# Placement of the GLA decay sums for heads 2 and 3 in the vector engine's mixer stream

A Trainium2 kernel in raw Bass, reviewed for correctness before it was run.

## The reference

~~~python
import math
import jax, jax.numpy as jnp
from jax import lax
import numpy as np
D_MODEL = 1024
BATCH = 1
SEQ = 512
DEPTH = 2
DEC_BATCH = 8
DEC_SEQ = 8
PAST_LEN = 4096
PAGE_SIZE = 128
N_MIXERS = 2
N_HEADS = 4
DK = D_MODEL // 8
DV = D_MODEL // 4
QK_W = N_HEADS * DK
V_W = N_HEADS * DV
CONV_W = 4
GATE_RANK = 16
GLA_NORMALIZER = 16.0
D_FF = ((8 * D_MODEL // 3 + 255) // 256) * 256
MLSTM_CHUNK = 64
GLA_CHUNK = 32
N_MLSTM = (DEPTH + 1) // 2
N_GLA = DEPTH // 2
EPS = 1e-6
kernel_name = 'hybrid_mlstm_gla_macaron_step'
def rmsnorm(x, w):
    xf = x.astype(jnp.float32)
    y = xf * lax.rsqrt(jnp.mean(xf * xf, axis=-1, keepdims=True) + EPS)
    return (y * w.astype(jnp.float32)).astype(x.dtype)
def swiglu(x, w_gate, w_up, w_down):
    return (jax.nn.silu(x @ w_gate) * (x @ w_up)) @ w_down
def causal_conv(u, buf, w, b):
    T = u.shape[1]
    full = jnp.concatenate([buf.astype(u.dtype), u], axis=1)
    y = sum(full[:, j:j + T] * w[j] for j in range(CONV_W)) + b
    return y, full[:, -(CONV_W - 1):]
def to_chunks(a, L):
    B, T = a.shape[:2]
    return jnp.moveaxis(a.reshape((B, T // L, L) + a.shape[2:]), 1, 0)
def from_chunks(a):
    n, B, L = a.shape[:3]
    return jnp.moveaxis(a, 0, 1).reshape((B, n * L) + a.shape[3:])
def mlstm_scan(q, k, v, ig, lf, C0, n0, m0):
    T = q.shape[1]
    L = math.gcd(T, MLSTM_CHUNK)
    causal = jnp.tril(jnp.ones((L, L), dtype=bool))
    f32 = jnp.float32
    def step(carry, xs):
        C, n, m = carry
        qc, kc, vc, ic, fc = xs
        b = jnp.cumsum(fc, axis=1)
        a = b + m[:, None, :]
        Dm = b[:, :, None, :] - b[:, None, :, :] + ic[:, None, :, :]
        Dm = jnp.where(causal[None, :, :, None], Dm, -jnp.inf)
        mt = jnp.maximum(a, jnp.max(Dm, axis=2))
        w_inter = jnp.exp(a - mt)
        qk = jnp.einsum('bthk,bshk->btsh', qc, kc) * jnp.exp(Dm - mt[:, :, None, :])
        num = jnp.einsum('btsh,bshv->bthv', qk, vc) + w_inter[..., None] * jnp.einsum('bthk,bhkv->bthv', qc, C)
        den = jnp.sum(qk, axis=2) + w_inter * jnp.einsum('bthk,bhk->bth', qc, n)
        h = num / jnp.maximum(jnp.abs(den), jnp.exp(-mt))[..., None]
        bL = b[:, -1]
        g = bL[:, None, :] - b + ic
        m_new = jnp.maximum(bL + m, jnp.max(g, axis=1))
        sc_prev = jnp.exp(bL + m - m_new)
        sc = jnp.exp(g - m_new[:, None, :])
        C_new = sc_prev[..., None, None] * C + jnp.einsum('bsh,bshk,bshv->bhkv', sc, kc, vc)
        n_new = sc_prev[..., None] * n + jnp.einsum('bsh,bshk->bhk', sc, kc)
        return (C_new, n_new, m_new), h
    xs = tuple(to_chunks(a.astype(f32), L) for a in (q, k, v, ig, lf))
    (C, n, m), hs = lax.scan(step, (C0.astype(f32), n0.astype(f32), m0.astype(f32)), xs)
    return from_chunks(hs), C, n, m
def gla_scan(q, k, v, la, S0):
    T = q.shape[1]
    L = math.gcd(T, GLA_CHUNK)
    causal = jnp.tril(jnp.ones((L, L), dtype=bool))
    f32 = jnp.float32
    def step(S, xs):
        qc, kc, vc, lc = xs
        b = jnp.cumsum(lc, axis=1)
        diff = b[:, :, None] - b[:, None, :]
        decay = jnp.exp(jnp.where(causal[None, :, :, None, None], diff, -jnp.inf))
        att = jnp.einsum('bthk,bshk,btshk->btsh', qc, kc, decay)
        o = jnp.einsum('btsh,bshv->bthv', att, vc) + jnp.einsum('bthk,bhkv->bthv', qc * jnp.exp(b), S)
        bL = b[:, -1]
        S_new = jnp.exp(bL)[..., None] * S + jnp.einsum('bshk,bshv->bhkv', kc * jnp.exp(bL[:, None] - b), vc)
        return S_new, o
    xs = tuple(to_chunks(a.astype(f32), L) for a in (q, k, v, la))
    S, os_ = lax.scan(step, S0.astype(f32), xs)
    return from_chunks(os_), S
def mlstm_mixer(x, conv_buf, C, n, m, w_in, conv_w, conv_b, b_i, b_f, hnorm_w, w_out):
    B, T, _ = x.shape
    proj = x @ w_in
    s0 = 2 * QK_W
    qk_pre, v, o, ig, fg = jnp.split(proj, [s0, s0 + V_W, s0 + 2 * V_W, s0 + 2 * V_W + N_HEADS], axis=-1)
    qk, new_buf = causal_conv(qk_pre, conv_buf, conv_w, conv_b)
    q, k = jnp.split(jax.nn.silu(qk), 2, axis=-1)
    q = q.reshape(B, T, N_HEADS, DK)
    k = k.reshape(B, T, N_HEADS, DK) * (DK ** -0.5)
    v = v.reshape(B, T, N_HEADS, DV)
    ig = (ig + b_i).astype(jnp.float32)
    lf = jax.nn.log_sigmoid((fg + b_f).astype(jnp.float32))
    h, C_new, n_new, m_new = mlstm_scan(q, k, v, ig, lf, C, n, m)
    h = rmsnorm(h, hnorm_w.reshape(N_HEADS, DV)).reshape(B, T, V_W)
    y = ((h * jax.nn.sigmoid(o.astype(jnp.float32))).astype(x.dtype)) @ w_out
    return (y.astype(x.dtype), new_buf.astype(conv_buf.dtype), C_new.astype(C.dtype),
            n_new.astype(n.dtype), m_new.astype(m.dtype))
def gla_mixer(x, S, w_in, w_a2, b_a, hnorm_w, w_out):
    B, T, _ = x.shape
    proj = x @ w_in
    q, k, v, g, a_low = jnp.split(proj, [QK_W, 2 * QK_W, 2 * QK_W + V_W, 2 * QK_W + 2 * V_W], axis=-1)
    q = q.reshape(B, T, N_HEADS, DK) * (DK ** -0.5)
    k = k.reshape(B, T, N_HEADS, DK)
    v = v.reshape(B, T, N_HEADS, DV)
    la = jax.nn.log_sigmoid((a_low @ w_a2 + b_a).astype(jnp.float32)) / GLA_NORMALIZER
    la = la.reshape(B, T, N_HEADS, DK)
    o, S_new = gla_scan(q, k, v, la, S)
    o = rmsnorm(o, hnorm_w.reshape(N_HEADS, DV)).reshape(B, T, V_W)
    y = ((o * jax.nn.silu(g.astype(jnp.float32))).astype(x.dtype)) @ w_out
    return y.astype(x.dtype), S_new.astype(S.dtype)
def trunk(x, C_all, n_all, m_all, conv_all, S_all, norm_w, final_norm_w, ffn_w_gate, ffn_w_up, ffn_w_down,
          mlstm_w_in, mlstm_conv_w, mlstm_conv_b, mlstm_b_i, mlstm_b_f, mlstm_hnorm_w, mlstm_w_out,
          gla_w_in, gla_w_a2, gla_b_a, gla_hnorm_w, gla_w_out):
    new_C, new_n, new_m, new_conv, new_S = [], [], [], [], []
    for l in range(DEPTH):
        x = x + 0.5 * swiglu(rmsnorm(x, norm_w[l, 0]), ffn_w_gate[l, 0], ffn_w_up[l, 0], ffn_w_down[l, 0])
        h = rmsnorm(x, norm_w[l, 1])
        j = l // N_MIXERS
        if l % N_MIXERS == 0:
            y, buf, C, n, m = mlstm_mixer(h, conv_all[j], C_all[j], n_all[j], m_all[j], mlstm_w_in[j],
                                          mlstm_conv_w[j], mlstm_conv_b[j], mlstm_b_i[j], mlstm_b_f[j],
                                          mlstm_hnorm_w[j], mlstm_w_out[j])
            new_C.append(C); new_n.append(n); new_m.append(m); new_conv.append(buf)
        else:
            y, S = gla_mixer(h, S_all[j], gla_w_in[j], gla_w_a2[j], gla_b_a[j], gla_hnorm_w[j], gla_w_out[j])
            new_S.append(S)
        x = x + y
        x = x + 0.5 * swiglu(rmsnorm(x, norm_w[l, 2]), ffn_w_gate[l, 1], ffn_w_up[l, 1], ffn_w_down[l, 1])
    out = rmsnorm(x, final_norm_w)
    return (out, jnp.stack(new_C), jnp.stack(new_n), jnp.stack(new_m), jnp.stack(new_conv), jnp.stack(new_S))
def setup_inputs(seed: int = 0) -> dict:
    key = jax.random.key(seed)
    ks = jax.random.split(key, 24)
    nrm = lambda k, shape, s: jax.random.normal(k, shape, jnp.float32) * s
    mlstm_in_w = 2 * QK_W + 2 * V_W + 2 * N_HEADS
    gla_in_w = 2 * QK_W + 2 * V_W + GATE_RANK
    f_bias = jnp.linspace(3.0, 6.0, N_HEADS, dtype=jnp.float32)[None, :] + nrm(ks[15], (N_MLSTM, N_HEADS), 0.01)
    return {
        'x_prompt': nrm(ks[0], (BATCH, SEQ, D_MODEL), 1.0),
        'x_sample': nrm(ks[1], (DEC_BATCH, DEC_SEQ, D_MODEL), 1.0),
        'state_mlstm_C': nrm(ks[2], (N_MLSTM, DEC_BATCH, N_HEADS, DK, DV), 0.5),
        'state_mlstm_n': nrm(ks[3], (N_MLSTM, DEC_BATCH, N_HEADS, DK), 0.5),
        'state_mlstm_m': nrm(ks[4], (N_MLSTM, DEC_BATCH, N_HEADS), 0.5),
        'state_mlstm_conv': nrm(ks[5], (N_MLSTM, DEC_BATCH, CONV_W - 1, 2 * QK_W), 1.0),
        'state_gla_S': nrm(ks[6], (N_GLA, DEC_BATCH, N_HEADS, DK, DV), 0.5),
        'norm_w': 1.0 + nrm(ks[7], (DEPTH, 3, D_MODEL), 0.02),
        'final_norm_w': 1.0 + nrm(ks[8], (D_MODEL,), 0.02),
        'ffn_w_gate': nrm(ks[9], (DEPTH, 2, D_MODEL, D_FF), D_MODEL ** -0.5),
        'ffn_w_up': nrm(ks[10], (DEPTH, 2, D_MODEL, D_FF), D_MODEL ** -0.5),
        'ffn_w_down': nrm(ks[11], (DEPTH, 2, D_FF, D_MODEL), D_FF ** -0.5),
        'mlstm_w_in': nrm(ks[12], (N_MLSTM, D_MODEL, mlstm_in_w), D_MODEL ** -0.5),
        'mlstm_conv_w': nrm(ks[13], (N_MLSTM, CONV_W, 2 * QK_W), CONV_W ** -0.5),
        'mlstm_conv_b': nrm(ks[14], (N_MLSTM, 2 * QK_W), 0.01),
        'mlstm_b_i': nrm(ks[16], (N_MLSTM, N_HEADS), 0.1),
        'mlstm_b_f': f_bias,
        'mlstm_hnorm_w': 1.0 + nrm(ks[17], (N_MLSTM, V_W), 0.02),
        'mlstm_w_out': nrm(ks[18], (N_MLSTM, V_W, D_MODEL), V_W ** -0.5),
        'gla_w_in': nrm(ks[19], (N_GLA, D_MODEL, gla_in_w), D_MODEL ** -0.5),
        'gla_w_a2': nrm(ks[20], (N_GLA, GATE_RANK, QK_W), GATE_RANK ** -0.5),
        'gla_b_a': nrm(ks[21], (N_GLA, QK_W), 0.01),
        'gla_hnorm_w': 1.0 + nrm(ks[22], (N_GLA, V_W), 0.02),
        'gla_w_out': nrm(ks[23], (N_GLA, V_W, D_MODEL), V_W ** -0.5),
    }
def reference(x_prompt, x_sample, state_mlstm_C, state_mlstm_n, state_mlstm_m, state_mlstm_conv, state_gla_S,
              norm_w, final_norm_w, ffn_w_gate, ffn_w_up, ffn_w_down,
              mlstm_w_in, mlstm_conv_w, mlstm_conv_b, mlstm_b_i, mlstm_b_f, mlstm_hnorm_w, mlstm_w_out,
              gla_w_in, gla_w_a2, gla_b_a, gla_hnorm_w, gla_w_out):
    B = x_prompt.shape[0]
    C0 = jnp.zeros((N_MLSTM, B, N_HEADS, DK, DV), state_mlstm_C.dtype)
    n0 = jnp.zeros((N_MLSTM, B, N_HEADS, DK), state_mlstm_n.dtype)
    m0 = jnp.zeros((N_MLSTM, B, N_HEADS), state_mlstm_m.dtype)
    conv0 = jnp.zeros((N_MLSTM, B, CONV_W - 1, 2 * QK_W), state_mlstm_conv.dtype)
    S0 = jnp.zeros((N_GLA, B, N_HEADS, DK, DV), state_gla_S.dtype)
    y_prompt, C_p, n_p, m_p, conv_p, S_p = trunk(
        x_prompt, C0, n0, m0, conv0, S0, norm_w, final_norm_w, ffn_w_gate, ffn_w_up, ffn_w_down,
        mlstm_w_in, mlstm_conv_w, mlstm_conv_b, mlstm_b_i, mlstm_b_f, mlstm_hnorm_w, mlstm_w_out,
        gla_w_in, gla_w_a2, gla_b_a, gla_hnorm_w, gla_w_out)
    y_sample, C_s, n_s, m_s, conv_s, S_s = trunk(
        x_sample, state_mlstm_C, state_mlstm_n, state_mlstm_m, state_mlstm_conv, state_gla_S,
        norm_w, final_norm_w, ffn_w_gate, ffn_w_up, ffn_w_down,
        mlstm_w_in, mlstm_conv_w, mlstm_conv_b, mlstm_b_i, mlstm_b_f, mlstm_hnorm_w, mlstm_w_out,
        gla_w_in, gla_w_a2, gla_b_a, gla_hnorm_w, gla_w_out)
    return (y_prompt, y_sample, C_p, n_p, m_p, conv_p, S_p, C_s, n_s, m_s, conv_s, S_s)
_drawn_inputs = setup_inputs
def setup_inputs(seed=0):
    import zlib
    import numpy as np
    out = dict(_drawn_inputs(seed))
    spreads = {}
    factors = {'final_norm_w': 2.995, 'mlstm_hnorm_w': 3.27, 'gla_b_a': 8.0, 'gla_hnorm_w': 6.328}
    for name, (base, spread) in spreads.items():
        noise = np.random.default_rng([zlib.crc32(name.encode()), seed]).standard_normal(out[name].shape)
        drawn = base * np.exp(spread * noise) if base else spread * noise
        out[name] = __import__('jax').numpy.asarray(drawn.astype(out[name].dtype))
    for name, factor in factors.items():
        out[name] = (out[name] * factor).astype(out[name].dtype)
    return out
~~~

## The kernel before

This version deadlocked:

~~~text
DeadlockException: Deadlock detected!
simulate(): machine quiescent with 21 timeline(s) still parked — deadlock:
  core 0 I-1154: parked on SemWait { wait: SyncWait { sync_type: semaphore, id: 114, ant_name: Some("lo_done"), wait_mode: sem_ge_imm, wait_value: Some(249), wait_reg: None }, receive_overhead_ns: 0 }
  core 0 I-12984: parked on SemWait { wait: SyncWait { sync_type: semaphore, id: 178, ant_name: Some("dsum_ready"), wait_mode: sem_ge_imm, wait_value: Some(3), wait_reg: None }, receive_overhead_ns: 8 }
  core 0 I-12986: parked on DeviceAcquire { device: Engine { engine: Activation, component: WAIT_STAGE }, role: OTHER, parts: DeviceParts { mask: 65535, mode: 0 } }
  core 0 I-12988: parked on DeviceAcquire { device: Engine { engine: Activation, component: WAIT_STAGE }, role: OTHER, parts: DeviceParts { mask: 65535, mode: 0 } }
  core 0 I-12990: parked on DeviceAcquire { device: Engine { engine: Activation, component: WAIT_STAGE }, role: OTHER, parts: DeviceParts { mask: 65535, mode: 0 } }
  core 0 I-15483: parked on SemWait { wait: SyncWait { sync_type: semaphore, id: 113, ant_name: Some("hi_done"), wait_mode: sem_ge_imm, wait_value: Some(249), wait_reg: None }, receive_overhead_ns: 7 }
  core 0 I-15485: parked on DeviceAcquire { device: Engine { engine: DVE, component: WAIT_STAGE }, role: OTHER, parts: DeviceParts { mask: 65535, mode: 0 } }
[cut]
~~~

Parts that the change does not touch are left out, as marked.

~~~python
import concourse.bass as bass
from concourse import mybir
from contextlib import ExitStack
import numpy as np
D_MODEL = 1024
SEQ, DEC_BATCH, DEC_SEQ = 512, 8, 8
N_HEADS, DK, DV = 4, 128, 256
CONV_W = 4
GATE_RANK = 16
GLA_NORMALIZER = 16.0
D_FF = 2816
EPS = 1e-6
P = 128
SAMPLE = DEC_BATCH * DEC_SEQ
TOK = SAMPLE + SEQ
HALF_TOK = TOK // 2
KT_X = D_MODEL // P
GROUPS = ((0, 8), (8, 8), (16, 6))
N_CH = SEQ // P
TT = 1 + N_CH
TILE_AT = [0] + [SAMPLE + P * c for c in range(N_CH)]
CUT = SAMPLE + 2 * P
TAIL = CONV_W - 1
LEVELS = (1, 2, 4, 8, 16, 32, 64)
S_LEVELS = tuple(w for w in LEVELS if 2 * w <= DEC_SEQ)
NEG = -1e30
QK_SCALE = DK ** -0.5
D_MAX = 1e12
N_NORMS = 7
# ... lines 30 to 50 left out
PHASES, N_PAIRS = schedule()
# ... lines 52 to 71 left out
C_ID, C_ONE, C_CAUSAL, C_CAUSAL_S = 0, P, 2 * P, 3 * P
C_BATCH = C_CAUSAL_S + SAMPLE
C_RESET = C_BATCH + DEC_BATCH
C_DROP = C_RESET + TOK
C_PICK = C_DROP + SAMPLE
C_ALL = C_PICK + N_HEADS * P
G_COLS = 2 * N_HEADS + GATE_RANK
G_ALL = KT_X * G_COLS
G_PAD = G_ALL - GATE_RANK + P
O_AT = (0, 2, 4, 7)
V_AT = (1, 3, 5, 6)
MX_O, MX_V = (1, 4, 7, 12), (2, 5, 8, 10)
N_LEV = len(LEVELS) + 1
def program(nc, io):
    f32, f32r = mybir.dt.float32, mybir.dt.float32r
    ALU, ACT = mybir.AluOpType, mybir.ActivationFunctionType
    ctx = ExitStack()
    with ctx:
        def sb(name, shape, dt=f32):
            return ctx.enter_context(nc.sbuf_tensor(name, shape, dt))
        def sem(name):
            return ctx.enter_context(nc.semaphore(name))
# ... lines 94 to 98 left out
        h_hi = inner.enter_context(nc.sbuf_tensor("h_hi", [P, 8, TOK], f32r))
        h_lo = inner.enter_context(nc.sbuf_tensor("h_lo", [P, 8, TOK], f32r))
# ... lines 101 to 131 left out
        pre_p = inner.enter_context(nc.sbuf_tensor("pre_p", [P, TAIL + SEQ], f32))
        pre_s = inner.enter_context(nc.sbuf_tensor("pre_s", [P, DEC_BATCH, TAIL + DEC_SEQ], f32))
# ... lines 134 to 138 left out
        ps = ctx.enter_context(nc.psum_tensor("ps", [P, 8, 512], f32))
# ... lines 140 to 173 left out
        PIECES = ((0, CUT), (CUT, TOK))
# ... lines 175 to 202 left out
        N_CONST = len(io["small"]) - 1
        CONST_ALL = 16 * N_CONST
# ... lines 205 to 302 left out
        def _(pe):
# ... lines 304 to 325 left out
            XN = (lambda k: xn_hi[:, k, :], lambda k: xn_lo[:, k, :])
            Y = (lambda k: h_lo[:, k, :], lambda k: h_hi[:, k // 2 + N_HEADS * (k % 2), :])
# ... lines 328 to 447 left out
            NUM = ((3, 5), (6, 7))
# ... lines 449 to 775 left out
        def _(act):
# ... lines 777 to 874 left out
            def mlstm():
                R = slice(0, N_HEADS)
# ... lines 877 to 1001 left out
        def _(dve):
            V = nc.vector
# ... lines 1004 to 1168 left out
            def mlstm_gates():
                R = slice(0, N_HEADS)
# ... lines 1171 to 1242 left out
                                               ALU.mult, ALU.mult))
                dve.wait_ge(og_done, 4 * (u // N_HEADS + 1))
                V.tensor_tensor(T2(7), T2(7), og[:, 2 * h:2 * h + 2, :], ALU.mult).then_inc(y_ready, 1)
                dve.wait_ge(y_hi, u + 1)
                V.tensor_tensor(xn_lo[:, 2 * h:2 * h + 2, :], T2(7), xn_hi[:, 2 * h:2 * h + 2, :].bitcast(f32),
                                ALU.subtract).then_inc(y_lo, 1)
            def take_output(u):
                dve.wait_ge(num_done, u + 1)
                for d in range(2):
                    for j, (a, b) in enumerate(PIECES):
                        ins = V.tensor_copy(T(7 + d)[:, a:b], ps[:, ((3, 5), (6, 7))[d][j], 0:b - a])
                ins.then_inc(ht_ready, 1)
            def mlstm_head(h):
                u = h
                if h:
                    dve.wait_ge(state_out, 32 * u)
                dve.wait_ge(bc_done, u + 1)
                g_col = cols[:, :, h]
                V.scalar_tensor_tensor(att_s(3), ps[0:SAMPLE, 0, 0:SAMPLE], g_col[0:SAMPLE, 0:1], causal_s,
                                       ALU.add, ALU.add)
                for c in range(N_CH):
                    at = TILE_AT[1 + c] - PIECES[c // 2][0]
                    ins = V.scalar_tensor_tensor(T(3)[:, c * P:(c + 1) * P], ps[:, c // 2, at:at + P],
                                                 g_col[:, 1 + c:2 + c], causal, ALU.add, ALU.add)
                ins.then_inc(e_ready, 1)
                V.tensor_copy(decays[:, h, 0:DEC_BATCH], samples(ps[:, 2, :])[:, :, DEC_SEQ - 1])
                for j in range(2):
                    ends = [TILE_AT[1 + c] + P - 1 - PIECES[j][0] for c in (2 * j, 2 * j + 1)]
                    V.tensor_copy(decays[:, h, DEC_BATCH + 2 * j:DEC_BATCH + 2 * j + 2],
                                  ps[:, 2 + j, ends[0]:ends[1] + 1:P])
                V.tensor_tensor(T(0)[:, 0:CUT], qt[:, h, 0:CUT], ps[:, 2, 0:CUT], ALU.mult)
                V.tensor_tensor(T(0)[:, CUT:], qt[:, h, CUT:], ps[:, 3, 0:TOK - CUT], ALU.mult).then_inc(qw_ready, 1)
                dve.wait_ge(qw_ready, u + 1)
                dve.wait_ge(ktok_done, u + 1)
                sc = cols[:, :, N_HEADS + h]
                own(V.tensor_scalar(k_tok_s[:, :], ps[0:SAMPLE, 7, 0:DK], sc[0:SAMPLE, 0:1], None, ALU.mult))
                V.tensor_tensor(k_tok[:, :, :], ps[:, 6, :].rearrange("p (c n) -> p c n", n=DK), bcast(sc[:, 1:], DK),
                                ALU.mult)
                sample_keys().then_inc(ktok_ready, 1)
                dve.wait_ge(e_exp, u + 1)
                dve.wait_ge(scores_done, u + 1)
                V.tensor_tensor(att_s(4), att_s(3), ps[0:SAMPLE, 5, 0:SAMPLE], ALU.mult)
                V.tensor_tensor(T(4)[:, 0:SEQ], T(3)[:, 0:SEQ], ps[:, 4, :], ALU.mult).then_inc(att_ready, 1)
                dve.wait_ge(u_done, u + 1)
                prompt_states(h)
                for c in range(N_CH):
                    upd = ps[:, 2, 448 + c:449 + c]
                    if c == 0:
                        own(V.tensor_copy(n_state[:, 0:1], upd))
                    else:
                        own(V.scalar_tensor_tensor(n_state[:, c:c + 1], n_state[:, c - 1:c],
                                                   decays[:, h, DEC_BATCH + c:DEC_BATCH + c + 1], upd,
                                                   ALU.mult, ALU.add))
                V.tensor_copy(n_out[:, h, 0:1], n_state[:, N_CH - 1:N_CH])
                own(V.tensor_tensor(n_out[:, h, 1:], n_in[:, h, :], decays[:, h, 0:DEC_BATCH], ALU.mult))
                V.tensor_tensor(n_out[:, h, 1:], n_out[:, h, 1:], ps[:, 2, 456:456 + DEC_BATCH], ALU.add)\
                    .then_inc(states_ready, 1)
                V.tensor_tensor(samples(T(1)), samples(T(0)), bcast(n_in[:, h, :], DEC_SEQ), ALU.mult)
                for c in range(1, N_CH):
                    ts = slice(TILE_AT[1 + c], TILE_AT[1 + c] + P)
                    ins = V.tensor_scalar(T(1)[:, ts], T(0)[:, ts], n_state[:, c - 1:c], None, ALU.mult)
                ins.then_inc(qn_ready, 1)
                take_output(u)
                dve.wait_ge(den_abs, u + 1)
                for j, (a, b) in enumerate(PIECES):
                    own(V.tensor_tensor(T(2)[:, a:b], T(2)[:, a:b], ps[:, j, 0:b - a], ALU.max))
                own(V.tensor_scalar(T(2), T(2), D_MAX, None, ALU.min))
                own(V.scalar_tensor_tensor(T(2), T(2), EPS, T(2), ALU.mult, ALU.mult))
                head_end(h, u, True)
            def gla_qk(j, ph):
                for pp in range(4):
                    split_next(j, pp // 2, pp % 2)
                    dve.wait_ge(pe_done, ph["base"] + pp + 1)
                    if pp == 0:
                        norm_rstd(ph["norm"])
                        dve.wait_ge(glow_copied, 1)
                        V.tensor_scalar(neg_b_a, b_a[:, :], -1.0, None, ALU.mult)
                        low = rows[0:GATE_RANK, 0, :]
                        V.tensor_tensor(low, low, rstd[0:GATE_RANK, :], ALU.mult).then_inc(alow_ready, 1)
                    for blk in range(2):
                        m, b = 2 * pp + blk, 4 * (pp % 2) + 2 * blk
                        dst = qt[:, m, :] if m < N_HEADS else kt[:, m - N_HEADS, :]
                        scale = QK_SCALE if m < N_HEADS else 1.0
                        ins = V.scalar_tensor_tensor(cut2(dst), ps[:, b:b + 2, 0:HALF_TOK], scale,
                                                     cut2(rstd[:, :]), ALU.mult, ALU.mult)
                    ins.then_inc(psum_free, 1)
                    if pp == 2:
                        decay_sums((0, 1))
            def decay_sums(heads):
                for h in heads:
                    dve.wait_ge(dln_done, h + 1)
                    V.tensor_tensor(dec(h), dec(h), T(8 + h % 2), ALU.add).then_inc(dsum_ready, 1)
            def gla_mix(j, ph):
                base = ph["base"]
                def split_at(idx):
                    split(ph, idx // 2, idx % 2)
                def take_o(h, blk):
                    if blk:
                        dve.wait_ge(pe_done, base + O_AT[h] + 1)
                    else:
                        dve.wait_ge(mx_done, MX_O[h])
                    V.tensor_tensor(cut2(og[:, 2 * h + blk, :]), ps[:, 2 * blk:2 * blk + 2, 0:HALF_TOK],
                                    cut2(rstd[:, :]), ALU.mult).then_inc(psum_free if blk else mx_free, 1)
                def take_v(h, part):
                    hs = slice(h * DV, (h + 1) * DV)
                    if part == 2:
                        dve.wait_ge(pe_done, base + V_AT[h] + 1)
                        V.tensor_tensor(v_tok[:, 4, hs], ps[:, 2, 0:DV], rstd_tok[:, 4:5].to_broadcast([P, DV]),
                                        ALU.mult).then_inc(psum_free, 1)
                    else:
                        dve.wait_ge(mx_done, MX_V[h] + part)
                        V.tensor_tensor(v_tok[:, 2 * part:2 * part + 2, hs], two(ps[:, part, :]),
                                        bcast(rstd_tok[:, 2 * part:2 * part + 2], DV), ALU.mult).then_inc(mx_free, 1)
                def take_rstd():
                    dve.wait_ge(rt_done, 1)
                    V.tensor_copy(rstd_tok[:, :], ps[:, 3, 0:TT]).then_inc(rt_taken, 1)
                    dve.wait_ge(rt_taken, 1)
                def take_diagonal(h):
                    bank = 4 if h == 1 else 6
                    dve.wait_ge(lvl_done[h % 2], N_LEV * (h // 2) + 1)
                    V.tensor_tensor(att(h)[0:SAMPLE, SEQ:TOK], ps[0:SAMPLE, bank + 1, 0:SAMPLE],
                                    ident[0:SAMPLE, 0:SAMPLE], ALU.mult)
                    V.tensor_tensor(att(h)[:, 0:SEQ].rearrange("p (c n) -> p c n", n=P),
                                    ps[:, bank, :].rearrange("p (c n) -> p c n", n=P), bcast_mid(ident, N_CH), ALU.mult)
                    dve.wait_ge(dec_ready, h + 1)
                    V.tensor_tensor(qt[:, h, :], qt[:, h, :], dec(h), ALU.mult).then_inc(lq_ready[h % 2], 1)
                def take_level(h, j):
                    w = LEVELS[j - 1]
                    bank = 4 if h == 1 else 6
                    lo = 0 if w in S_LEVELS else SAMPLE
                    dve.wait_ge(lvl_done[h % 2], N_LEV * (h // 2) + j + 1)
                    if w in S_LEVELS:
                        V.copy_predicated(att(h)[0:SAMPLE, SEQ:TOK], level_mask[0:SAMPLE, j, 0:SAMPLE],
                                          ps[0:SAMPLE, bank + 1, 0:SAMPLE])
                    V.copy_predicated(att(h)[:, 0:SEQ].rearrange("p (c n) -> p c n", n=P),
                                      bcast_mid(level_mask[:, j, :], N_CH),
                                      ps[:, bank, :].rearrange("p (c n) -> p c n", n=P))
                    kv, qv, dv = (a[:, lo:].rearrange("p (n w) -> p n w", w=2 * w)
                                  for a in (kt[:, h, :], qt[:, h, :], dec(h)))
                    V.tensor_tensor(kv[:, :, 0:w], kv[:, :, 0:w], bcast(dv[:, :, 2 * w - 1], w), ALU.mult)\
                        .then_inc(dve_chain, 1)
                    V.tensor_tensor(qv[:, :, w:], qv[:, :, w:], bcast(dv[:, :, w - 1], w), ALU.mult)
                    chain[0] += 1
                    dve.wait_ge(dve_chain, chain[0])
                    V.tensor_tensor(dv[:, :, 2 * w - 1], dv[:, :, 2 * w - 1], dv[:, :, w - 1], ALU.mult)\
                        .then_inc(lq_ready[h % 2], 1)
                def take_keys(h):
                    dve.wait_ge(ktok_done, N_HEADS + h + 1)
                    own(V.tensor_copy(k_tok_s[:, :], ps[0:SAMPLE, 5, 0:DK]))
                    V.tensor_copy(k_tok[:, :, :], ps[:, 4, :].rearrange("p (c n) -> p c n", n=DK))
                    sample_keys().then_inc(ktok_ready, 1)
                def take_updates(h):
                    dve.wait_ge(state_out, 32 * (N_HEADS + h))
                    dve.wait_ge(u_done, N_HEADS + h + 1)
                    for c in range(N_CH):
                        upd = ps[:, 4 + c // 2, (c % 2) * DV:(c % 2 + 1) * DV]
                        end = TILE_AT[1 + c] + P - 1
                        if c == 0:
                            ins = V.tensor_copy(state[:, 0, :], upd)
                        else:
                            ins = V.scalar_tensor_tensor(state[:, c, :], state[:, c - 1, :], dec(h)[:, end:end + 1],
                                                         upd, ALU.mult, ALU.add)
                        if c < N_CH - 1:
                            own(ins)
                    ins.then_inc(states_ready, 1)
                def take_sample(h):
                    dve.wait_ge(og_done, 4 + 2 * h + 2)
                    dve.wait_ge(num_s_done, h + 1)
                    V.tensor_tensor(T2(7)[:, :, 0:SAMPLE], two(ps[:, 4 if h < 2 else 7, 0:2 * SAMPLE]),
                                    og[:, 2 * h:2 * h + 2, 0:SAMPLE], ALU.mult).then_inc(ht_s_ready, 1)
                def take_prompt(h):
                    dve.wait_ge(num_done, N_HEADS + h + 1)
                    V.tensor_tensor(T2(7)[:, :, SAMPLE:TOK], ps[:, 4:6, :], og[:, 2 * h:2 * h + 2, SAMPLE:TOK],
                                    ALU.mult).then_inc(ht_ready, 1)
                def take_sample_updates(h, part, bank):
                    dve.wait_ge(us_half, 2 * h + part + 1)
                    for b in range(4 * part, 4 * part + 4):
                        upd = ps[:, bank + (b % 4) // 2, (b % 2) * DV:(b % 2 + 1) * DV]
                        end = b * DEC_SEQ + DEC_SEQ - 1
                        ins = V.scalar_tensor_tensor(state_s[:, b, :], state_s[:, b, :], dec(h)[:, end:end + 1], upd,
                                                     ALU.mult, ALU.add)
                    ins.then_inc(state_ready if part else st_half, 1)
                def variance(h, bank):
                    dve.wait_ge(hsum_done, N_HEADS + h + 1)
                    V.tensor_scalar(T(9)[:, 0:SAMPLE], ps[:, bank + 1, 0:SAMPLE], 1.0 / DV, EPS, ALU.mult, ALU.add)
                    V.tensor_scalar(T(9)[:, SAMPLE:TOK], ps[:, bank, :], 1.0 / DV, EPS, ALU.mult, ALU.add)\
                        .then_inc(hvar_ready, 1)
                def normed(h):
                    dve.wait_ge(hr_ready, N_HEADS + h + 1)
                    for a in range(2):
                        m = 2 * h + a
                        ins = V.scalar_tensor_tensor(T(7 + a), T(7 + a), head_w[:, 1, m:m + 1], T(9),
                                                     ALU.mult, ALU.mult)
                    ins.then_inc(y_ready, 1)
                def low(h):
                    dve.wait_ge(y_hi, N_HEADS + h + 1)
                    V.tensor_tensor(y_lo_of(h), T2(7), y_hi_of(h).bitcast(f32), ALU.subtract).then_inc(y_lo, 1)
                split_at(1)
                take_rstd()
                take_o(0, 0)
                take_o(0, 1)
                split_at(2)
                take_v(0, 0)
                take_v(0, 1)
                take_v(0, 2)
                decay_sums((2, 3))
                for h in range(2):
                    split_at(V_AT[h + 1])
                    take_o(h + 1, 0)
                    take_o(h + 1, 1)
                    split_at(V_AT[h + 1] + 1)
                    take_v(h + 1, 0)
                    take_v(h + 1, 1)
                    take_v(h + 1, 2)
                split_at(7)
                take_v(3, 0)
                take_v(3, 1)
                take_v(3, 2)
                split_at(8)
                take_o(3, 0)
                take_o(3, 1)
                take_diagonal(0), take_diagonal(1)
                for at in range(1, N_LEV):
                    take_level(0, at), take_level(1, at)
                take_keys(0), take_diagonal(2)
                take_updates(0), take_level(2, 1)
                take_sample(0), take_level(2, 2)
                take_sample_updates(0, 0, 4), take_level(2, 3)
                take_sample_updates(0, 1, 4), take_level(2, 4)
                take_prompt(0), take_level(2, 5)
                variance(0, 4), take_level(2, 6)
                normed(0), take_level(2, 7)
                take_keys(1), take_diagonal(3)
                low(0)
                take_level(3, 1)
                take_updates(1), take_level(3, 2)
                take_sample(1), take_level(3, 3)
                take_sample_updates(1, 0, 4), take_level(3, 4)
                take_sample_updates(1, 1, 4), take_level(3, 5)
                take_prompt(1), take_level(3, 6)
                variance(1, 4), take_level(3, 7)
                normed(1), take_keys(2)
                low(1)
                take_updates(2), take_sample(2)
                take_sample_updates(2, 0, 4)
                take_sample_updates(2, 1, 6)
                take_prompt(2)
                variance(2, 6)
                take_keys(3)
                normed(2)
                take_updates(3)
                low(2)
                take_sample(3)
                take_prompt(3)
                variance(3, 6)
                split_at(9)
                normed(3)
                take_sample_updates(3, 0, 4)
                low(3)
                take_sample_updates(3, 1, 6)
            def gla_out(j, ph):
                norm = ph["norm"] + 1
                for pp in range(4):
                    if pp:
                        split_next(j, pp // 2, pp % 2)
                    add_to_x(ph, pp, 1.0, final=True)
                    xn_low(norm, 2 * pp)
                    xn_low(norm, 2 * pp + 1)
                    add_squares(norm, pp)
            V.memset(gate_raw[:, G_ALL:G_PAD], 0.0).then_inc(pad_ready, 1)
            for pp in range(4):
                xn_low(0, 2 * pp)
                xn_low(0, 2 * pp + 1)
                add_squares(0, pp)
                if pp == 0:
                    split(PHASES[0], 0, 0)
            dve.wait_ge(const_in, CONST_ALL)
            V.tensor_copy(level_mask[:, :, :].rearrange("p l n -> p (l n)"), v_tok[:, 0, :])
            dve.wait_ge(gate_hi_done, 1)
            V.tensor_tensor(gate_lo[:, :], gate_raw, gate_hi[:, :].bitcast(f32), ALU.subtract).then_inc(gate_lo_done, 1)
            dve_phases = {"G": g_phase, "D": d_phase, "QK": qk_phase, "V": v_phase, "O": o_phase, "OUT": out_phase}
            gla_phases = {"QK": gla_qk, "MIX": gla_mix, "OUT": gla_out}
            for j, ph in enumerate(PHASES):
                if ph["norm"] == 4:
                    gla_phases[ph["kind"]](j, ph)
                    continue
                if ph["kind"] == "OUT":
                    gates_token_major(ph["mixer"])
                    mlstm_gates()
                    for h in range(N_HEADS):
                        mlstm_head(h)
                dve_phases[ph["kind"]](j, ph)
            dve.wait_ge(pe_done, N_PAIRS + 1)
            norm_rstd(N_NORMS - 1)
            for m in range(KT_X):
                V.scalar_tensor_tensor(x[:, m, :], x[:, m, :], norm_w[:, N_NORMS - 1, m:m + 1], rstd[:, :],
                                       ALU.mult, ALU.mult).then_inc(final_ready, 1)
def kernel(**inputs):
    import concourse.bacc as bacc
    from concourse.bass_utils import run_bass_kernel_spmd
    a = {k: np.asarray(v) for k, v in inputs.items()}
    table, level = constants()
    def tiles(w):
        w = w.reshape(-1, w.shape[-2] // P, P, w.shape[-1] // P, P)
        return w.transpose(0, 3, 2, 1, 4).reshape(-1, P, w.shape[1] * P)
    def by_feature(v):
        v = v.reshape(v.shape[:-1] + (-1, P))
        return np.moveaxis(v, -1, 0)
    w0, w1 = a["mlstm_w_in"][0], a["gla_w_in"][0]
    wide = 2 * N_HEADS * DK + 2 * N_HEADS * DV
    tokens = np.concatenate([a["x_sample"].reshape(SAMPLE, D_MODEL), a["x_prompt"].reshape(SEQ, D_MODEL)])
    arrays = {
        "x": by_feature(tokens).transpose(0, 2, 1),
        "w_gate": tiles(a["ffn_w_gate"]), "w_up": tiles(a["ffn_w_up"]), "w_down": tiles(a["ffn_w_down"]),
        "w_mix": np.concatenate([tiles(w0[:, :wide]), tiles(a["mlstm_w_out"]),
                                 tiles(w1[:, :wide]), tiles(a["gla_w_out"])]),
        "state_c": a["state_mlstm_C"][0], "state_g": a["state_gla_S"][0],
    }
    norms = np.concatenate([a["norm_w"].reshape(6, D_MODEL), a["final_norm_w"][None]])
    small = {
        "norm_w": by_feature(norms),
        "table": table, "level": level,
        "head_w": by_feature(np.concatenate([a["mlstm_hnorm_w"], a["gla_hnorm_w"]])),
        "conv_w": by_feature(np.concatenate([a["mlstm_conv_w"][0], a["mlstm_conv_b"]])).transpose(0, 2, 1),
        "conv_in": by_feature(a["state_mlstm_conv"][0]).transpose(0, 3, 1, 2),
        "gates0": w0[:, wide:].reshape(KT_X, P, -1).transpose(1, 0, 2),
        "gates1": w1[:, wide:].reshape(KT_X, P, -1).transpose(1, 0, 2),
        "gate_bias": np.stack([a["mlstm_b_i"][0], a["mlstm_b_f"][0]], 1),
        "m_in": a["state_mlstm_m"][0].T,
        "w_a2": a["gla_w_a2"][0],
        "b_a": by_feature(a["gla_b_a"][0]),
        "n_in": a["state_mlstm_n"][0].transpose(2, 1, 0),
    }
    outs = {
        "y": (P, KT_X, TOK), "c_p": (N_HEADS, DK, DV), "s_p": (N_HEADS, DK, DV),
        "c_s": (DEC_BATCH, N_HEADS, DK, DV), "s_s": (DEC_BATCH, N_HEADS, DK, DV),
        "n_out": (P, N_HEADS, DEC_BATCH + 1), "m_out": (N_HEADS, DEC_BATCH + 1),
        "conv_out": (P, KT_X, DEC_BATCH + 1, TAIL),
    }
    nc = bacc.Bacc("TRN2", target_bir_lowering=False, num_devices=1, dynamic_dma_scratch_size=1024)
    io, feed = {"small": []}, {}
    for group in (arrays, small):
        for name, v in group.items():
            v = np.ascontiguousarray(v)
            feed["in_" + name] = v
            ap = nc.dram_tensor("in_" + name, v.shape, mybir.dt.from_np(v.dtype), kind="ExternalInput").ap()
            if group is small:
                io["small"].append(ap)
            else:
                io[name] = ap
    for name, shape in outs.items():
        io[name] = nc.dram_tensor("out_" + name, shape, mybir.dt.float32, kind="ExternalOutput").ap()
    program(nc, io)
    r = run_bass_kernel_spmd(nc, [feed], core_ids=[0]).results[0]
    o = {name: r["out_" + name] for name in outs}
    y = o["y"].transpose(2, 1, 0).reshape(TOK, D_MODEL)
    n = o["n_out"].transpose(2, 1, 0)
    m = o["m_out"].T
    conv = o["conv_out"].transpose(2, 3, 1, 0).reshape(DEC_BATCH + 1, TAIL, D_MODEL)
    return (y[SAMPLE:].reshape(1, SEQ, D_MODEL), y[:SAMPLE].reshape(DEC_BATCH, DEC_SEQ, D_MODEL),
            o["c_p"][None, None], n[None, 0:1], m[None, 0:1], conv[None, 0:1], o["s_p"][None, None],
            o["c_s"][None], n[None, 1:], m[None, 1:], conv[None, 1:], o["s_s"][None])
~~~

## The change

The GLA mixer runs as hand-ordered engine streams. In them the scalar engine rounds weight tiles to a high part and builds the gate decays, while the vector engine forms the low parts, evacuates PSUM and adds the two halves of each log-decay. The change issues the decay sums of heads 2 and 3 right after the first half of head 0's output gate is evacuated, instead of after head 0's values. The scalar engine can then finish those decays before it turns to the weight tiles of the next pair, and the additions fill a gap while the tensor engine completes the other half of the gate.

~~~diff
--- before.py
+++ after.py
@@ -1439,14 +1439,14 @@
                     V.tensor_tensor(y_lo_of(h), T2(7), y_hi_of(h).bitcast(f32), ALU.subtract).then_inc(y_lo, 1)
                 split_at(1)
                 take_rstd()
                 take_o(0, 0)
+                decay_sums((2, 3))
                 take_o(0, 1)
                 split_at(2)
                 take_v(0, 0)
                 take_v(0, 1)
                 take_v(0, 2)
-                decay_sums((2, 3))
                 for h in range(2):
                     split_at(V_AT[h + 1])
                     take_o(h + 1, 0)
                     take_o(h + 1, 1)
~~~

## The check

The check is the build for the chip, then a run in the instruction-level simulator with its race detector on. The run must end, and the outputs must be finite and agree with the reference within bounds. The ways it can end:

A. it passes
B. a data race: two accesses to the same memory (SBUF, PSUM or DRAM) that nothing orders, a PSUM bank conflict among them
C. a semaphore race: a wait that different increments can meet, or an increment or clear that is not ordered with a wait and can change what the wait sees
D. deadlock or hang: instructions wait on each other for ever, whether the build finds the cycle, the simulator stops, or the run times out
E. NaN or inf turns up in an output or on the way
F. wrong values: finite, but they differ from the reference by more than the check allows
G. a read of memory that was never written or still holds another tile's data, or an access out of bounds
H. the build refuses the kernel: no space, an operand or instruction that the hardware rules do not allow, or a check of the builder such as low-precision accumulation
I. the chip stops the program with an error

## The review, before the run

**The old cycle.** The log shows ACT parked on `dsum_ready` >= 3 and DVE parked on `hi_done` >= 249. `decay_sums` increments `dsum_ready` once per head, so value 3 is head 2's sum.

The schedule is hidden, so tile 249 has to be located by counting.
- One FFN has 22 gate/up pairs and 3 × 4 down pairs, which is 34.
- The mLSTM mixer has 16 pairs, and three FFNs come before the GLA mixer, so QK starts at pair 118 and MIX at pair 122.
- At two tiles per pair, `hi_done` 249 is the first tile of MIX pair 2, which is `split_at(2)`.

In the old order `split_at(2)` stood before `decay_sums((2, 3))`. ACT held back the high part of pair 2 until the sum, and DVE held back the sum until that high part. The `lo_done` >= 249 wait fits as a consequence of the same stall.

**The new order.** DVE now runs `split_at(1)`, `take_rstd()`, `take_o(0, 0)`, `decay_sums((2, 3))`, `take_o(0, 1)`, `split_at(2)`. Both sums precede the wait for tile 249, so this edge of the cycle is gone. If ACT also needs `dsum_ready` 4 before pair 2, that is satisfied by the same call.

**Can the sums wait on something later in DVE's own stream?** They need `dln_done` 3 and 4. ACT reached the `dsum_ready` 3 wait in the failed run, so head 2's logarithm was presumably issued by then.

However, that run had already passed `take_o(0, 1)`. If PE issued the gate matmuls of heads 2 and 3 after V of head 0, they would sit behind bank 2. That bank is released by `take_o(0, 1)`'s `psum_free`, which now comes after the sums, and a new deadlock would result.

This is the place that deserves the least trust, because the PE and ACT code is not shown. The other arrangement is likelier. QK alternates banks 0–3 and 4–7, and the gate product needs `alow_ready`, raised at QK `pp == 0`. Gates placed behind V of head 0 would stall PE for the whole logarithm chain.

**Head 3's logarithm.** If ACT works head by head, it needs `dsum_ready` 3, then builds head 3, then raises `dln_done` 4. DVE supplies 3 before it waits for 4, so either ACT order is served.

**Data ordering.** The add reads and writes `dec(h)` and reads `T(8 + h % 2)`, behind `dve.wait_ge(dln_done, h + 1)`. ACT's later use is behind `dsum_ready`. The operations jumped over write `og`, `v_tok` and presumably the low weight parts, not `dec`, `T(8)` or `T(9)`. The next DVE writes to `T(8)` and `T(9)` are in `take_sample(0)` and `variance(0, 4)`, far later on the same engine. No new race is visible.

**Counts.** `dsum_ready` still totals four increments in head order. `decay_sums` does not use `own` or `chain`, so `dve_chain` values stay aligned. `mx_free` and `psum_free` keep their relative order.

**PSUM.** The sums touch SBUF only. Banks 0 and 1 are released by `take_o(0, 0)` before them. Banks 2 and 3 are held a little longer, and PE's reuse is presumably covered by `psum_free`.

**Rest of MIX, reached for the first time since the stall.**
- Heads 0 and 1 finish in banks 4 and 5 while heads 2 and 3 run levels in 6 and 7.
- `T2(7)` is rewritten by `take_sample(h)` only after `low(h - 1)`.
- `T(9)` is rewritten by `variance` only after the previous `normed`.
- `k_tok` for head 1 is rewritten after both halves of head 0's sample update.

These orders look consistent, though their PE side is unseen.

**Numerics, shapes, build.** The arithmetic is unchanged and no operand or allocation changed. Values, finiteness and operand legality are as before.

Chances: A 64%, B 6%, C 3%, D 18%, E 1%, F 5%, G 1%, H 1%, I 1%.

Forecast: A.

## The result

The version failed with a data race.

~~~text
RaceCondition: Single-core race (core 0)
WRITE(scratch) without proper synchronization with prior op READ(scratch) which is DVE instruction #1241, but this WRITE is only synchronized with DVE instructions through #1239.
Prior Instruction I-15874 : DVE TensorTensor wait:S[y_hi]>=7 out=[dt.float32r@h_hi_set+1152:[[4608, 128], [2304, 2], [1, 576]]] in=[dt.float32@scratch_set+4032:[[5760, 128], [1, 1152]], dt.float32@h_lo_set+2304:[[4608, 128], [1, 1152]]] op=AluOpType.subtract  update:S[y_lo]++1
Current Instruction I-15877 : DVE TensorTensor wait:S[num_s_done]>=4 out=[dt.float32@scratch_set+4032:[[5760, 128], [576, 2], [1, 64]]] in=[dt.float32@ps_set+3584:[[4096, 128], [1, 128]], dt.float32@og_set+3456:[[4608, 128], [576, 2], [1, 64]]] op=AluOpType.mult  update:S[ht_s_ready]++1
~~~

## The repair

A later version passed the same check. Against the failing version:

~~~diff
--- before.py
+++ after.py
@@ -1401,18 +1401,19 @@
                             ins = V.tensor_copy(state[:, 0, :], upd)
                         else:
                             ins = V.scalar_tensor_tensor(state[:, c, :], state[:, c - 1, :], dec(h)[:, end:end + 1],
                                                          upd, ALU.mult, ALU.add)
                         if c < N_CH - 1:
                             own(ins)
                     ins.then_inc(states_ready, 1)
                 def take_sample(h):
                     dve.wait_ge(og_done, 4 + 2 * h + 2)
+                    dve.wait_ge(y_lo, N_HEADS + h)
                     dve.wait_ge(num_s_done, h + 1)
                     V.tensor_tensor(T2(7)[:, :, 0:SAMPLE], two(ps[:, 4 if h < 2 else 7, 0:2 * SAMPLE]),
                                     og[:, 2 * h:2 * h + 2, 0:SAMPLE], ALU.mult).then_inc(ht_s_ready, 1)
                 def take_prompt(h):
                     dve.wait_ge(num_done, N_HEADS + h + 1)
                     V.tensor_tensor(T2(7)[:, :, SAMPLE:TOK], ps[:, 4:6, :], og[:, 2 * h:2 * h + 2, SAMPLE:TOK],
                                     ALU.mult).then_inc(ht_ready, 1)
                 def take_sample_updates(h, part, bank):
                     dve.wait_ge(us_half, 2 * h + part + 1)
~~~

## Why

The message names two neighbours in the tail of `gla_mix`, lines the change did not touch. The prior instruction waits `y_hi` >= 7. In `low(h)` that is `N_HEADS + h + 1`, so h = 2. It reads `T2(7)`: scratch offset 4032 is 7 × 576, and 1152 elements cover `T(7)` and `T(8)`. The current instruction waits `num_s_done` >= 4. In `take_sample(h)` that is `h + 1`, so h = 3. It writes the first 64 columns of those same two tiles.

The order in the stream is `take_updates(3)`, `low(2)`, `take_sample(3)`. `low(2)` increments `y_lo` when it completes, but `take_sample(3)` waits only on `og_done` and `num_s_done`. Neither wait proves that `low(2)` has finished reading. Both instructions run on DVE, but the detector does not take program order between two such DVE instructions as completion.

The numbers in the message fit the code. `take_updates(3)` issues four vector instructions and calls `own(ins)` on the first three. If `low(2)` is #1241, the four are #1237 to #1240. The last instruction under `own` is then #1239, the limit the tool states. The body of `own` is in lines left out, so this reading is an inference, though an exact fit.

The other heads escape by position. Between `low(0)` and `take_sample(1)` stand two `take_level` calls, each with `dve.wait_ge(dve_chain, chain[0])`, and `take_updates(1)`. Between `low(1)` and `take_sample(2)` stands `take_updates(2)` with its `own` calls. A wait on a later DVE instruction covers the earlier read, as the tool's "through #1239" shows. For head 3 `take_updates(3)` stands before `low(2)`, which leaves no DVE instruction between the read and the overwrite.

The moved `decay_sums((2, 3))` did not create this. In the older code `split_at(2)` stood before `decay_sums((2, 3))` on DVE. The log shows DVE parked on `hi_done` >= 249 and ACT on `dsum_ready` >= 3, the increment made by head 2's sum. With the sums ahead of `split_at(2)`, the run got as far as `take_sample(3)`. The deadlock had hidden the race, whose lines are the same in both versions.

The repair is the single line `dve.wait_ge(y_lo, N_HEADS + h)` in `take_sample`. For h = 3 it waits for 7: four increments from the mLSTM heads, then `low(0)`, `low(1)` and `low(2)`. The seventh is the one `low(2)` raises on completion, so the overwrite cannot start before the read has ended. This is a real ordering, and it cures the fault.

It adds no cycle. In every case `low(h - 1)` stands before `take_sample(h)` in the same stream, and for h = 0 the four mLSTM increments come earlier still. For heads 0 to 2 the wait appears redundant. `take_prompt(3)`, which overwrites the remaining columns, follows on the same engine and is covered by the same wait. The repair shows no other line.

The failing run does not show what lies after `take_sample(3)`. The later version's pass shows that the moved sums and the added wait together suffice for this check.

## On a chip

Nothing shown settles whether this would do harm on a chip. The Trainium skill's page "VectorE: DVE Perf Modes" reports that consecutive vector instructions without a semaphore are unsafe for a read after a write, but it measures no read followed by an overwrite, which is this case. If the write did overtake the read, `low(2)` would subtract from head 3's sample values and corrupt head 2's low part.

## The review in hindsight

The step that went wrong is "`T2(7)` is rewritten by `take_sample(h)` only after `low(h - 1)`", followed by "These orders look consistent". It took position in the DVE stream as ordering, and looked for no wait between the two instructions. It also covered all heads with one sentence, although the hand-written tail differs per head.

The printed code was enough to point at the fault, though the tensor engine code behind `num_s_done`, which might have carried the ordering, is left out. Head 2 reads `low(1)` then `take_updates(2), take_sample(2)`. Head 3 reads `take_updates(3)`, `low(2)`, `take_sample(3)`, with no DVE wait on a DVE semaphore between the last two. `take_level`, `take_rstd` and `mlstm_head` all make DVE wait on semaphores that DVE itself raises, which shows that the file does not treat program order as completion.

The account of the old deadlock and of why the move clears it was borne out, at least as far as `take_sample(3)`. "No new race is visible" also holds for the moved lines. The largest doubt, 18% on D, went to a renewed deadlock; B got 6%.

## What to carry to other kernels

When a change clears a deadlock, review everything after the old stall as untested code, because the earlier run never reached it. For each scratch tile used again on one engine, look between the last reader and the next writer for an explicit drain, or for a wait that can be met only once that reader, or a later datapath instruction of its engine, has completed (an increment on a sequencer nop does not by itself show this); program order alone did not satisfy the race detector here. In a hand-interleaved schedule do this for every head, since waits belonging to other work may cover most of them by accident and leave the last one bare.
